# A change to a kernel

A Trainium2 kernel in raw Bass. Each change is traced through the code before it is run; then its result is given, and at the end why.

## The inputs

From the reference program:

~~~python
D_MODEL = 1024
BATCH = 1
SEQ = 512
DEPTH = 1
PLE_DIM = 256
MIX_WIDTH = D_MODEL
ATTN_WIDTH = MIX_WIDTH // 2
SGU_WIDTH = MIX_WIDTH - ATTN_WIDTH
HEAD_DIM = 64
N_ATTN_HEADS = ATTN_WIDTH // HEAD_DIM
N_SGU_GROUPS = 4
SGU_GROUP_DIM = SGU_WIDTH // N_SGU_GROUPS
SGU_CHUNK = 128
DILATION_PAIRS = ((128, 1), (512, 4), (2048, 16))
QBLK = 128
D_FF = ((8 * D_MODEL + 3 * 256 - 1) // (3 * 256)) * 256
PROJ_COLS = 3 * ATTN_WIDTH + 2 * SGU_WIDTH
EPS = 1e-6
NEG = -1e30
DEPTH_2 = 2
N_MIXERS = 2
N_A_LAYERS = (DEPTH_2 + 1) // 2
N_B_LAYERS = DEPTH_2 // 2
Q_BLOCK = 128
SB_HEADS = 16
SB_HEAD_DIM = D_MODEL // SB_HEADS
DSA_HEADS = 16
DSA_LATENT = 128
DSA_V_DIM = D_MODEL // DSA_HEADS
IDX_HEADS = 8
IDX_DIM = 64
TOPK_MAX = 256
DSA_IN = DSA_HEADS * DSA_LATENT + DSA_LATENT + IDX_HEADS * IDX_DIM + IDX_DIM + IDX_HEADS
NUM_BUCKETS = 32
MAX_DISTANCE = 128
FFN_DIM = 2816
CONV_W = 3
RMS_EPS = 1e-6
NEG_2 = -1e30
_drawn_inputs = setup_inputs
def setup_inputs(seed=0):
    out = dict(first_inputs(seed))
    for name, value in second_inputs(seed + 1).items():
        if name != "x":
            out[name + "_2"] = value
    return out
def setup_inputs(seed=0):
    import zlib
    import numpy as np
    out = dict(_drawn_inputs(seed))
    spreads = {}
    factors = {'sgu_ln_g': 3.478,
     'sgu_ln_b': 6.822,
     'b_pe_gate': 8.0,
     'ada_b_2': 6.372,
     'norm_mix_2': 6.356,
     'norm_ffn_2': 4.896,
     'dsa_q_norm_2': 8.0,
     'dsa_k_norm_2': 8.0,
     'rel_bias_2': 5.067,
     'ffn_conv_b_2': 8.0}
    for name, (base, spread) in spreads.items():
        noise = np.random.default_rng([zlib.crc32(name.encode()), seed]).standard_normal(out[name].shape)
        drawn = base * np.exp(spread * noise) if base else spread * noise
        out[name] = __import__('jax').numpy.asarray(drawn.astype(out[name].dtype))
    for name, factor in factors.items():
        out[name] = (out[name] * factor).astype(out[name].dtype)
    return out
~~~

## The kernel

This version passes the check below. Parts that the changes do not touch are left out, as marked.

~~~python
from contextlib import ExitStack
import math
import numpy as np
import concourse.bass as bass
from concourse import mybir
F32 = mybir.dt.float32
F32R = mybir.dt.float32r
BF16 = mybir.dt.bfloat16
U32 = mybir.dt.uint32
ACT = mybir.ActivationFunctionType
ALU = mybir.AluOpType
P = 128
S = 512
D = 1024
DC = D // P
# ... lines 16 to 20 left out
FC = FF // P
# ... lines 22 to 32 left out
SPLIT = 2
X_PARTS = 4
# ... lines 35 to 37 left out
PHASES = [("z", 4), ("u", 4), ("q", 4), ("k", 4), ("v", 4), ("out1", 8), ("gu1", 2 * FC), ("down1", FC),
          ("pe_proj", 2), ("pe_gate", 8),
          ("bq", 8), ("bk", 8), ("bv", 8), ("out2", 8), ("gu2", 2 * FC), ("down2", FC),
          ("qi", 4), ("ki", 1), ("lat", 1), ("dq", 16), ("uv", 1), ("out3", 8), ("gu3", 2 * FC), ("down3", FC)]
START, _n = {}, 0
for _name, _count in PHASES:
    START[_name] = _n
    _n += _count
N_BLOCKS = _n
COUNT = dict(PHASES)
TILES = [("z", "act", 4), ("u", "act", 4), ("q", "act", 4), ("k", "act", 4), ("v", "act", 4), ("out1", "act", 8),
         ("gu1", "dve", 44), ("pe_proj", "act", 8), ("pe_gate", "act", 8), ("bq", "act", 8), ("bk", "act", 8),
         ("bv", "act", 8), ("out2", "x", 8), ("gu2", "dve", 44), ("qi", "act", 4), ("ki", "act", 1),
         ("lat", "act", 1), ("dq", "act", 16), ("uv", "act", 8), ("out3", "x", 8), ("gu3", "dve", 44)]
FREED, _t = {}, {"act": 0, "dve": 0, "x": 0}
for _name, _eng, _count in TILES:
    FREED[_name] = (_eng, dict(_t))
    _t[_eng] += _count
FREED["end"] = ("act", dict(_t))
SPLITS = [("pre_mix", 8), ("sgu", 4), ("attn", 4), ("pre_ffn", 8), ("down1", FC), ("p", 2), ("pe_gate", 8), ("mix0", 8),
          ("battn", 8), ("ffn0", 8), ("down2", FC), ("mix1", 8), ("dattn", 8), ("ffn1", 8), ("down3", FC)]
SPLIT_AT, _n = {}, 0
# ... lines 60 to 65 stand in the diff
NORM_CHUNKS = {name: sum(groups) for name, groups in NORM_GROUPS.items()}
SQUARE_AT, GROUP_AT, ADDED_AT, _k, _g = {}, {}, {}, 0, 0
for _name, _groups in NORM_GROUPS.items():
    SQUARE_AT[_name], GROUP_AT[_name], ADDED_AT[_name] = _k, _g, _k - _g
    _k, _g = _k + sum(_groups), _g + len(_groups)
def square_place(name, c):
    before = 0
    for g, size in enumerate(NORM_GROUPS[name]):
# ... lines 74 to 76 left out
X_AT = {"post_mix": 0, "post_ffn": 8, "pe_gate": 16, "out2": 24, "down2": 32, "out3": 40, "down3": 48}
T_AT = {"pre_mix": 0, "sgu": 8, "attn": 12, "pre_ffn": 16, "mix0": 24, "ffn0": 32, "mix1": 40, "ffn1": 48}
# ... lines 79 to 81 left out
VEC, _n = {}, 0
for _name, _count in VECS:
    VEC[_name] = _n
    _n += _count
N_VECS = _n
CONSTS = ["ident", "ones", "neg_ones", "neg_suffix", "upper", "causal", "strict"]
def two_blocks(nc, x_in, p_in, vecs_in, stream_in, ada_in, consts_in, bias_in, onehot_in, rel_in, wi_in,
# ... lines 89 to 92 left out
    def sem(name):
        return ctx.enter_context(nc.semaphore(name))
    with ctx:
        x = sb("x", [P, DC, S])
        a_hi = sb("a_hi", [P, DC, S], F32R)
        a_lo = sb("a_lo", [P, DC, S], F32R)
# ... lines 99 to 102 left out
        tmp = sb("tmp", [P, 4, S])
        y = sb("y", [P, DC, S])
        bias = sb("bias", [P, DC, S])
# ... lines 106 to 159 left out
        def mod(layer, which, c):
            return mods[:, layer * MOD + which * DC + c:layer * MOD + which * DC + c + 1]
        def f32(ap):
            return ap.bitcast(F32)
        raw_landed = [sem(f"raw_landed{j}") for j in range(RAW)]
        zeroed = sem("zeroed")
        split_begun = sem("split_begun")
        high_ready = sem("high_ready")
        split_ready = sem("split_ready")
        block_done = sem("block_done")
        banks_free = {"act": sem("banks_free_act"), "dve": sem("banks_free_dve")}
        down_done = sem("down_done")
        down_taken = sem("down_taken")
        vecs_landed, consts_landed, bias_landed = sem("vecs_landed"), sem("consts_landed"), sem("bias_landed")
        x_landed = [sem(f"x_landed{j}") for j in range(X_PARTS)]
        rows_landed, cond_landed, p_landed, wi_landed = sem("rows_landed"), sem("cond_landed"), sem("p_landed"), sem("wi_landed")
        onehot_landed = sem("onehot_landed")
# ... lines 177 to 183 stand in the diff
        mixed_ready, mixed_step, sgu_ready = sem("mixed_ready"), sem("mixed_step"), sem("sgu_ready")
        post_step = sem("post_step")
        silu_ready, conv_base, conv_step, hidden_ready = sem("silu_ready"), sem("conv_base"), sem("conv_step"), sem("hidden_ready")
        cond_ready, ada_done, ada_copied, mods_ready = sem("cond_ready"), sem("ada_done"), sem("ada_copied"), sem("mods_ready")
        ada_landed = [sem(f"ada_landed{j}") for j in range(4)]
        pe_ready, gate_ready, gate_step = sem("pe_ready"), sem("gate_ready"), sem("gate_step")
        index_init = sem("index_init")
        rel_row, rel_copied, rel_stored, tables_landed = sem("rel_row"), sem("rel_copied"), sem("rel_stored"), sem("tables_landed")
        out_stored = sem("out_stored")
        wi_split, wi_ready, wi_taken = sem("wi_split"), sem("wi_ready"), sem("wi_taken")
        relu_ready, index_ready, index_added = sem("relu_ready"), sem("index_ready"), sem("index_added")
        qsq_ready, qsum_ready, qrms_ready = sem("qsq_ready"), sem("qsum_ready"), sem("qrms_ready")
        k_diag_ready, k_rstd_ready, k_scaled = sem("k_diag_ready"), sem("k_rstd_ready"), sem("k_scaled")
        lat_split, uv_ready, selected, top_step = sem("lat_split"), sem("uv_ready"), sem("selected"), sem("top_step")
        def freed(name, n):
            eng, before = FREED[name]
# ... lines 200 to 205 stand in the diff
            pe.wait_ge(banks_free["dve"], 4 + before["dve"])
        def pe_three_passes(pe, o, lhs_hi, lhs_lo, rhs_hi, rhs_lo, start, stop, **kw):
# ... lines 208 to 232 stand in the diff
                        pe_tile(pe, name, j, r * 4 + j)
                done = n // 4 * 4
            for i in range(done, n):
                pe_tile(pe, name, i % 4, i)
        def pe_token_tiles(pe, name, halves=1):
            pe_begin(pe, name)
            for h in range(halves):
                for b in range(4):
                    i = 4 * h + b
                    s = (START[name] + i) % SPLIT
                    pe.wait_ge(split_ready, START[name] + i + 1)
                    for t in range(TT):
                        if h and b == 0:
                            pe.wait_ge(*freed(name, t + 1))
                        for k2 in range(2):
                            k = 2 * b + k2
# ... lines 249 to 255 stand in the diff
            return (bank[0] if name in ("post_ffn", "mix1") else bank[4])[:, 0:TT]
        def pe_sum_group(pe, name, g):
            size, before = NORM_GROUPS[name][g], sum(NORM_GROUPS[name][:g])
            if size > 1:
# ... lines 260 to 262 left out
            for t in range(TT):
                m = pe.matmul(sum_columns(name)[:, t:t + 1], square_sum[:, (GROUP_AT[name] + g) % 2, t * P:(t + 1) * P], ones[:, 0:1],
                              start=g == t == 0, stop=g == len(NORM_GROUPS[name]) - 1, skip_group_check=True)
# ... lines 266 to 269 left out
        def pe_norm(pe, name, first=0):
            for g in range(first, len(NORM_GROUPS[name])):
                pe_sum_group(pe, name, g)
            pe_spread(pe, name)
        def pe_down(pe, name, n, norm=None):
            def chunk(j, i, start=False, stop=False):
# ... lines 276 to 282 stand in the diff
                    m = pe_three_passes(pe, bank[c][:], w_hi[:, s, c * P:(c + 1) * P], w_lo[:, s, c * P:(c + 1) * P],
                                        hi, lo, start, stop, skip_group_check=True)
                    if stop and c < DC - 1:
                        m.then_inc(down_done, 1)
                    elif c == (3 if start else DC - 1):
# ... lines 288 to 297 left out
        def attention(name, heads):
            sems = {k: sem(f"{name}_{k}") for k in
                    ("scores", "scaled", "masked", "exp", "rden", "normed", "turned", "copied", "out", "evac")}
# ... lines 301 to 307 left out
        def pe_attention(pe, sems, units, queries, keys, values, probs, mask, evacuated, read="masked"):
            n = len(units)
            for step in range(n + 4):
                if step < n:
                    h, i = units[step]
                    cols = P * (i + 1)
                    if step >= 3:
                        pe.wait_ge(sems[read], step - 2)
# ... lines 316 to 339 left out
        def dve_attention(v, sems, units, tables, base, low=None, scaled=False):
            for step in range(len(units) + 5):
                if low is not None and step >= 5 and units[step - 5][0] % 2 and units[step - 5][1] == TT - 1:
                    low(v, units[step - 5][0] // 2)
                if step < len(units):
# ... lines 345 to 347 left out
                    v.wait_ge(sems["scaled" if scaled else "scores"], u + 1)
                    if u >= 4 and not scaled:
                        v.wait_ge(sems["turned"], u - 3)
                    v.tensor_tensor_reduce(tmp[:, u % 4, 0:cols], (tmp[:, u % 4, :] if scaled else bank[u % 3])[:, 0:cols], tables(h, cols),
                                           -1.0, 3e38, ALU.add, ALU.min, neg_max[:, base + u:base + u + 1]).then_inc(sems["masked"], 1)
# ... lines 353 to 361 left out
        def act_attention(a, sems, units, probs, base, evacuate, scale=None):
            late = scale is not None
            for step in range(len(units) + 3 + late):
                if late and step < len(units):
# ... lines 366 to 371 left out
                    a.activation(tmp[:, u % 4, 0:cols], bank[u % 3][:, 0:cols], ACT.Copy, scale=scale(h, i)).then_inc(sems["scaled"], 1)
# ... lines 373 to 393 left out
        b_z, b_neg, b_exp, b_ln, b_sp, b_hi, b_lo, b_e, b_a, b_out, b_evac = (
            sem(f"b_{k}") for k in ("scores", "neg_abs", "exp", "ln", "softplus", "high", "low", "logits", "weights", "out", "evac"))
# ... lines 396 to 458 left out
        def dve_stick(v):
            for h in range(B_HEADS):
# ... lines 461 to 466 left out
                for k, n in enumerate(B_ORDER):
                    v.wait_ge(b_ln, 3 * h + k + 1)
                    v.scalar_tensor_tensor(soft_buf(h, n), b_bank(h, n)[:, 0:B_COLS[n]], 0.0, soft_buf(h, n),
                                           ALU.max, ALU.add).then_inc(b_sp, 1)
# ... lines 471 to 474 left out
        def dve_low_of_bank(v, name, c, b):
            v.wait_ge(hi_ready, SPLIT_AT[name] + c + 1)
            v.tensor_tensor(a_lo[:, c, :], b[:], f32(a_hi[:, c, :]), ALU.subtract).then_inc(lo_ready, 1)
        def act_stick(a):
            for step in range(B_HEADS + 3):
                if step < B_HEADS:
# ... lines 481 to 484 left out
                    for k, n in enumerate(B_ORDER):
                        a.wait_ge(b_exp, 3 * h + k + 1)
                        a.activation(soft_buf(h, n), soft_buf(h, n), ACT.Ln, bias=1.0).then_inc(b_ln, 1)
# ... lines 488 to 499 left out
        def act_squares(a, name, srcs, waits):
            for c, src in enumerate(srcs):
                a.wait_ge(*waits(c))
                act_square(a, name, c, src)
# ... lines 504 to 517 left out
        def act_rms(a, name):
            a.wait_ge(inverse_step, 5 * inverse_index(name) + 1)
            a.activation(rms[:, 0, :], rms[:, 1, :], ACT.Sqrt).then_inc(rms_ready, 1)
        def dve_inverse(v, steps, sums, width, rms_done, n):
            mean, r, a, b = (steps[:, k, :] for k in range(1, 5))
            v.tensor_scalar(mean, sums, 1.0 / width, EPS, ALU.mult, ALU.add).then_inc(inverse_step, 1)
# ... lines 524 to 530 left out
            v.scalar_tensor_tensor(mean, b, 1.5, r, ALU.add, ALU.mult).then_inc(inverse_step, 1)
            v.wait_ge(inverse_step, 5 * n + 5)
        def dve_diag(v, name, add=True):
            s = NORM_INDEX[name]
            if add:
                dve_add_squares(v, name)
            v.wait_ge(group_used, GROUP_AT[name] + len(NORM_GROUPS[name]))
# ... lines 538 to 540 left out
        def dve_add_square(v, name, c):
            g, place, added = square_place(name, c)
            if place:
# ... lines 544 to 547 left out
                v.tensor_tensor(group, group, squares[:, added % 2, :], ALU.add).then_inc(sq_added, 1)
        def dve_add_squares(v, name):
            for c in range(NORM_CHUNKS[name]):
                dve_add_square(v, name, c)
# ... lines 552 to 569 stand in the diff
                if shift is None:
                    a.activation(a_hi[:, first + c, :], tmp[:, c % 4, :], ACT.Copy).then_inc(hi_ready, 1)
                else:
                    a.activation(a_hi[:, first + c, :], tmp[:, c % 4, :], ACT.Identity, bias=shift(c)).then_inc(hi_ready, 1)
        first_hi, first_lo = lat_hi[:], lat_lo[:]
        def act_split_first_hidden(a, name):
            if name == "down1":
                a.wait_ge(*freed("gu1", 2))
            else:
                a.wait_ge(hidden_ready, 2 + FC * (name == "down3") + 1)
            a.activation(first_hi, big[:, 0, :], ACT.Copy).then_inc(hi_ready, 1)
        def dve_split_first_hidden(v, name):
            v.wait_ge(hi_ready, SPLIT_AT[name] + 1)
            v.tensor_tensor(first_lo, big[:, 0, :], f32(first_hi), ALU.subtract).then_inc(lo_ready, 1)
        def act_split_hidden(a, name):
            for t in range(1, FC):
                if t == 1:
                    a.wait_ge(block_done, START[name])
                if t >= 5:
                    a.wait_ge(block_done, START[name] + t - 3)
                if name == "down1":
                    a.wait_ge(*freed("gu1", 2 * t + 2))
                else:
                    a.wait_ge(hidden_ready, 2 + FC * (name == "down3") + t + 1)
                a.activation(a_hi[:, t % 4, :], big[:, t, :], ACT.Copy).then_inc(hi_ready, 1)
        def dve_split_hidden(v, name):
            for t in range(1, FC):
                v.wait_ge(hi_ready, SPLIT_AT[name] + t + 1)
                v.tensor_tensor(a_lo[:, t % 4, :], big[:, t, :], f32(a_hi[:, t % 4, :]), ALU.subtract).then_inc(lo_ready, 1)
        def wait_down(e, n, c):
            if c < DC - 1:
                e.wait_ge(down_done, (DC - 1) * n + c + 1)
            else:
                e.wait_ge(block_done, START[("down1", "down2", "down3")[n]] + FC)
        block = ctx.enter_context(nc.Block())
        @block.sync
        def _(sp):
            for j in range(X_PARTS):
                part = slice(j * DC // X_PARTS, (j + 1) * DC // X_PARTS)
                sp.dma_start(x[:, part, :], x_in[:, part, :]).then_inc(x_landed[j], 16)
# ... lines 610 to 615 left out
            with sp.Fori(1, N_BLOCKS // RAW) as r:
                for j in range(RAW):
                    load(j, r * RAW + j)
            for b in range(N_BLOCKS // RAW * RAW, N_BLOCKS):
# ... lines 620 to 625 left out
        def _(pool):
            def split(j, s, b, turn, wait=True):
                pool.wait_ge(raw_landed[j], turn * 16 + 16)
                if wait:
                    pool.wait_ge(block_done, b - (SPLIT - 1))
                pool.sem_inc(split_begun, 1)
# ... lines 632 to 637 stand in the diff
                    for j in range(first, first + RAW):
                        split(j % RAW, j % SPLIT, r * RAW + j, r + j // RAW)
                for b in range(first + turns * RAW, end):
                    split(b % RAW, b % SPLIT, b, b // RAW)
            pool.memset(big[64:P, 0:A_HEADS:2, :], 0.0).then_inc(zeroed, 1)
            pool.wait_ge(zeroed, 1)
            pool.memset(big[0:64, 1:A_HEADS:2, :], 0.0).then_inc(zeroed, 1)
# ... lines 645 to 657 stand in the diff
                    pool.wait_ge(b_hi, 3 * h + (1, 2, 0).index(n) + 1)
# ... lines 659 to 675 stand in the diff
            pe.wait_ge(z_normed, 2 * 16 + TT)
            pe.wait_ge(ws_masked, 1)
            for g in range(GROUPS):
                if g == 3:
# ... lines 680 to 684 left out
            pe_tiles(pe, "k")
            pe_token_tiles(pe, "v")
            pe_norm(pe, "sgu")
            pe.wait_ge(*freed("v", 4))
            pe.wait_ge(mixed_step, 4)
            pe.wait_ge(zeroed, 2)
            pe_attention(pe, a_sems, a_units,
                         lambda h, i: big[:, h, i * P:(i + 1) * P],
                         lambda h, cols: big[:, 16 + h // 2, 0:cols],
# ... lines 694 to 710 stand in the diff
                for t in range(4):
                    pe.wait_ge(*freed("pe_proj", 4 * b + t - 3))
                    for k in range(2):
                        o = (2 * t + k) * P
                        m = pe_three_passes(pe, bank[t][:], w_hi[:, s, o:o + P], w_lo[:, s, o:o + P],
                                            a_hi[:, 4 + k, :], a_lo[:, 4 + k, :], k == 0, k == 1)
# ... lines 717 to 736 stand in the diff
                for k in range(DC):
                    m = pe_three_passes(pe, bank[7][:, t * 8:(t + 1) * 8], a_hi[:, k, t * P:(t + 1) * P],
                                        a_lo[:, k, t * P:(t + 1) * P], wi_hi[:, k, :], wi_lo[:, k, :], k == 0, k == DC - 1)
            m.then_inc(wi_ready, 1)
            def index_scores(n):
# ... lines 742 to 748 left out
                pe.matmul(bank[(4, 6)[n % 2]][:, 0:cols], big[:, 16 + h // 2, i * P:(i + 1) * P], tmp[:, 2 + h % 2, 0:cols],
                          start=True, stop=True).then_inc(index_ready, 1)
            def head_sum(m):
                pe.wait_ge(qsq_ready, m + 1)
                for t in range(TT):
                    p = pe.matmul(head_sums[:, m * TT + t:m * TT + t + 1], tmp[:, m % 2, t * P:(t + 1) * P], ones[:, 0:1],
# ... lines 755 to 769 left out
            s = START["uv"] % SPLIT
            pe.wait_ge(split_ready, START["uv"] + 1)
# ... lines 772 to 782 left out
            pe.wait_ge(inverse_step, 5 * 10 + 1)
            pe_attention(pe, d_sems, d_units,
                         lambda h, i: big[:, h, i * P:(i + 1) * P],
                         lambda h, cols: k_lat[:, 0:cols],
# ... lines 787 to 796 stand in the diff
            a.activation(dst, bank[n % 4][:], func, **kw).then_inc(banks_free["act"], 1)
        def act_query_pair(a, name, c, scale):
            a.wait_ge(block_done, START[name] + c + 1)
            for half in range(2):
                rows = slice(64 * half, 64 * half + 64)
                m = a.activation(big[rows, 2 * c + half, :], bank[c % 4][rows, :], ACT.Copy, scale=scale)
            m.then_inc(banks_free["act"], 1)
        def ada_load(a, n, m):
            a.dma_start(y_flat[:, m * D:(m + 1) * D], ada_in[bass.ds(n, 1)].rearrange("o p k -> (o p) k")).then_inc(ada_landed[m], 16)
        def act_conv(a, layer):
            phase = "gu2" if layer == 0 else "gu3"
            a.preload_act_table(ACT.Silu)
            def turn(r, split=False):
                for jj in range(2):
                    a.wait_ge(hidden_ready, layer * FC + jj + 1 + 2 * r)
                    for g in range(2):
                        n = 2 * jj + g
                        col = VEC["conv"] + (layer * FC + jj) * 8 + 4 * g
                        a.wait_ge(block_done, START[phase] + n + 1 + 4 * r)
                        a.activation(tmp[:, n, :], bank[n][:], ACT.Identity, bias=vecs[:, bass.ds(r * 16 + (col + 3), 1)],
# ... lines 817 to 819 left out
                    a.activation(tmp[:, 2 * jj, :], tmp[:, 2 * jj, :], ACT.Silu).then_inc(silu_ready, 1)
                    if split and jj == 0:
# ... lines 822 to 824 left out
            turn(FC // 2 - 1, split=True)
# ... lines 826 to 828 left out
        def act_x_squares(a, name, update):
            act_squares(a, name, [x[:, c, :] for c in range(DC)], lambda c: (x_ready, X_AT[update] + c + 1))
        def act_stream_squares(a, name, n, tile_ready, done):
            for c in range(DC):
                tile_ready(c)
                b = bank[c % n][:]
                act_square(a, name, c, b)
                a.activation(y[:, c, :], b, ACT.Copy).then_inc(done, 1)
# ... lines 837 to 842 stand in the diff
            a.dma_start(sgu_b[:], sgu_b_in.partition_broadcast(P)).then_inc(rows_landed, 16)
            a.dma_start(bs[:].rearrange("p g i -> p (g i)"), bs_in.partition_broadcast(P)).then_inc(rows_landed, 16)
            a.dma_start(ws[:], ws_in).then_inc(rows_landed, 16)
            a.dma_start(cond[:], c_in.partition_broadcast(P)).then_inc(cond_landed, 16)
# ... lines 847 to 856 stand in the diff
            for n in range(2):
                a.activation(y_flat[0:D_HEADS, n * (SPAN // 2):(n + 1) * (SPAN // 2)], bank[6 + n][0:D_HEADS, 0:SPAN // 2],
                             ACT.Copy).then_inc(rel_copied, 1)
            a.wait_ge(rel_copied, 2)
            a.dma_start(scratch, y_flat[0:D_HEADS, 0:SPAN]).then_inc(rel_stored, 16)
            for t in range(TT):
                act_tile(a, "z", t, START["z"] + 3, big[:, 16 + t, :], ACT.Gelu_apprx_tanh)
            for c in range(4):
                act_tile(a, "u", c, START["u"] + c, big[:, 12 + c, :], ACT.Gelu_apprx_tanh)
# ... lines 866 to 871 left out
            a.activation(z_rstd[:], z_rstd[:], ACT.Sqrt).then_inc(z_std, 1)
# ... lines 873 to 888 left out
            act_squares(a, "attn", [big[:, c, :] for c in range(4)], lambda c: (a_sems["evac"], c + 1))
            act_rms(a, "attn")
            act_high(a, "attn", 4)
            act_stream_squares(a, "post_mix", 4, lambda c: a.wait_ge(block_done, START["out1"] + c + 1), banks_free["act"])
# ... lines 893 to 897 left out
            def silu_turn(r, split=False):
                for jj in range(2):
# ... lines 900 to 902 left out
                    a.wait_ge(block_done, START["gu1"] + 2 * jj + 1 + 4 * r)
                    a.activation(tmp[:, 2 * jj, :], bank[2 * jj][:], ACT.Silu).then_inc(silu_ready, 1)
# ... lines 905 to 911 left out
            for k in range(2):
                a.activation(a_hi[:, 4 + k, :], big[:, 22 + k, :], ACT.Copy).then_inc(hi_ready, 1)
# ... lines 914 to 916 left out
            for c in range(DC):
                if c % 4 < 3:
                    a.wait_ge(pe_ready, 3 * (c // 4) + c % 4 + 1)
                else:
                    a.wait_ge(block_done, START["pe_proj"] + c // 4 + 1)
                a.activation(big[:, c, :], bank[c % 4][:], ACT.Copy).then_inc(banks_free["act"], 1)
            for c in range(DC):
                a.wait_ge(x_ready, X_AT["post_ffn"] + c + 1)
                a.activation(a_hi[:, c, :], x[:, c, :], ACT.Copy).then_inc(hi_ready, 1)
            for c in range(DC):
                if c >= 4:
                    a.wait_ge(x_ready, X_AT["pe_gate"] + c - 3)
                act_tile(a, "pe_gate", c, START["pe_gate"] + c, tmp[:, c % 4, :], ACT.Sigmoid, bias=vec("b_pe_gate", c))
# ... lines 930 to 944 left out
            for c in range(DC):
                a.wait_ge(b_evac, 2 * c + 2)
                a.activation(a_hi[:, c, :], big[:, 2 * c, :], ACT.Copy).then_inc(hi_ready, 1)
# ... lines 948 to 960 left out
                act_tile(a, "qi", c, START["qi"] + c, big[:, 16 + c, :])
            a.wait_ge(block_done, START["ki"] + 1)
            a.activation(tmp[0:64, 2, :], bank[0][0:64, :], ACT.Copy)
            a.activation(tmp[64:P, 3, :], bank[0][64:P, :], ACT.Copy).then_inc(banks_free["act"], 1)
# ... lines 965 to 967 left out
            def head_square(m):
# ... lines 969 to 972 left out
                a.activation(tmp[:, m % 2, :], bank[m % 4][:], ACT.Square).then_inc(qsq_ready, 1)
                if m == 0:
                    a.activation(lat_hi[:], bank[0][:], ACT.Copy).then_inc(lat_split, 1)
                a.activation(k_lat[:] if m == 0 else big[:, m - 1, :], bank[m % 4][:], ACT.Copy).then_inc(banks_free["act"], 1)
# ... lines 977 to 983 left out
            for m in range(1, D_HEADS + 1):
                head_square(m)
                if m == 1:
                    a.wait_ge(inverse_step, 5 * 9 + 1)
                    a.activation(rms[:, 0, :], rms[:, 1, :], ACT.Sqrt).then_inc(qrms_ready, 1)
# ... lines 989 to 991 left out
            a.activation(q_rms[:, 0, :], q_rms[:, 1, :], ACT.Sqrt).then_inc(qrms_ready, 1)
            a.wait_ge(selected, 4)
            for h in range(2):
                for t in range(TT):
                    if h == 0 or t < 3:
                        a.wait_ge(uv_ready, 4 * h + t + 1)
                    else:
                        a.wait_ge(block_done, START["uv"] + 1)
                    a.activation(big[:, 16 + 2 * t + h, :], bank[t][:], ACT.Copy).then_inc(banks_free["act"], 1)
            def d_evacuate(a, c):
                a.activation(a_hi[:, c, :], bank[6 + c % 2][:], ACT.Copy).then_inc(hi_ready, 1)
# ... lines 1003 to 1010 left out
        def dve_post_norm(v, name, n, norm=None):
            g = "ln_" + name
            for c in range(DC + 1):
                if c < DC:
                    v.scalar_tensor_tensor(tmp[:, c % 4, :], y[:, c, :], vec(g, c), rstd_bank[:], ALU.mult, ALU.mult).then_inc(post_step, 1)
                if c >= 1:
                    v.wait_ge(post_step, DC * n + c)
                    v.tensor_tensor(x[:, c - 1, :], x[:, c - 1, :], tmp[:, (c - 1) % 4, :], ALU.add).then_inc(x_ready, 1)
# ... lines 1019 to 1022 left out
        def dve_ada(v, n, m, part):
            w = y_flat[:, m * D:(m + 1) * D]
            v.tensor_tensor_reduce(w, w, cond[:], 1.0, 0.0, ALU.mult, ALU.add, ada_part[:, part:part + 1]).then_inc(ada_done, 1)
        def dve_conv(v, layer):
            phase = "gu2" if layer == 0 else "gu3"
            def turn(r, split=False):
                for jj in range(2):
                    for g in range(2):
# ... lines 1031 to 1033 left out
                        v.scalar_tensor_tensor(tmp[:, n, 1:S], bank[n][:, 0:S - 1], vecs[:, bass.ds(r * 16 + (col + 1), 1)],
                                               tmp[:, n, 1:S], ALU.mult, ALU.add).then_inc(conv_step, 1)
                        v.wait_ge(conv_step, layer * 2 * FC + n + 1 + 4 * r)
                        v.scalar_tensor_tensor(tmp[:, n, 2:S], bank[n][:, 0:S - 2], vecs[:, bass.ds(r * 16 + col, 1)],
                                               tmp[:, n, 2:S], ALU.mult, ALU.add).then_inc(banks_free["dve"], 1)
# ... lines 1039 to 1041 left out
                    v.tensor_tensor(big[:, bass.ds(r * 2 + jj, 1), :].rearrange("p o s -> p (o s)"), tmp[:, 2 * jj, :],
                                    tmp[:, 2 * jj + 1, :], ALU.mult).then_inc(hidden_ready, 1)
# ... lines 1044 to 1048 left out
        def dve_residual(v, update, layer, which, ready, n, norm=None):
            for c in range(DC):
                ready(c)
                v.scalar_tensor_tensor(x[:, c, :], bank[c % n][:], mod(layer, which, c), x[:, c, :], ALU.mult,
                                       ALU.add).then_inc(x_ready, 1)
# ... lines 1054 to 1058 left out
        def _(v):
# ... lines 1060 to 1077 left out
            v.tensor_scalar(z_rstd[:], z_mv[:, :, 1], EPS, None, ALU.add).then_inc(z_step, 16)
# ... lines 1079 to 1081 left out
            for n in range(16):
                t, g = n // 4, n % 4
                zg = big[:, 16 + t, g * P:(g + 1) * P]
                v.tensor_scalar(zg, zg, z_mv[:, n, 0:1], z_rstd[:, n:n + 1], ALU.subtract, ALU.mult).then_inc(z_normed, 1)
# ... lines 1086 to 1089 left out
            for t in range(TT):
                zt = big[:, 16 + t, :].rearrange("p (g i) -> p g i", g=GROUPS)
                v.wait_ge(z_step, 33 + t + 1)
                v.tensor_tensor(zt, zt, sgu_b[:].unsqueeze(1).broadcast_to([P, GROUPS, P]), ALU.add).then_inc(z_normed, 1)
            for g in range(GROUPS):
                v.wait_ge(mixed_ready, g + 1)
                v.tensor_tensor(tmp[:, g, :].rearrange("p (t i) -> p t i", t=TT), bank[5 + g % 3][:].rearrange("p (t i) -> p t i", t=TT),
                                bs[:, g, :].unsqueeze(1).broadcast_to([P, TT, P]), ALU.add).then_inc(mixed_step, 1)
# ... lines 1098 to 1100 left out
                v.tensor_tensor(big[:, 12 + g, :], big[:, 12 + g, :], tmp[:, g, :], ALU.mult).then_inc(sgu_ready, 1)
# ... lines 1102 to 1108 left out
            v.wait_ge(block_done, START["out1"])
            dve_scale_split(v, "sgu", "sgu", 4, lambda c: big[:, 12 + c, :], lambda c: vec("sgu_out_norm", c), first=4)
            v.wait_ge(bias_landed, 16)
            dve_attention(v, a_sems, a_units, lambda h, cols: bias[:, h, S - cols:S], 0)
# ... lines 1113 to 1118 left out
            def product_turn(r, split=False):
                for jj in range(2):
                    v.wait_ge(silu_ready, jj + 1 + 2 * r)
                    v.wait_ge(block_done, START["gu1"] + 2 * jj + 2 + 4 * r)
                    v.tensor_tensor(big[:, bass.ds(r * 2 + jj, 1), :].rearrange("p o s -> p (o s)"), tmp[:, 2 * jj, :],
                                    bank[2 * jj + 1][:], ALU.mult).then_inc(banks_free["dve"], 2)
# ... lines 1125 to 1137 left out
            v.tensor_tensor(mods[:], mods[:], vec("ada_b_2", 0, 2 * MOD), ALU.add).then_inc(mods_ready, 1)
# ... lines 1139 to 1146 left out
            for k in range(2):
                v.wait_ge(hi_ready, SPLIT_AT["p"] + k + 1)
                v.tensor_tensor(a_lo[:, 4 + k, :], big[:, 22 + k, :], f32(a_hi[:, 4 + k, :]), ALU.subtract).then_inc(lo_ready, 1)
            dve_diag(v, "post_ffn")
            dve_post_norm(v, "post_ffn", 1)
            for c in range(DC):
                v.wait_ge(hi_ready, SPLIT_AT["pe_gate"] + c + 1)
                v.tensor_tensor(a_lo[:, c, :], x[:, c, :], f32(a_hi[:, c, :]), ALU.subtract).then_inc(lo_ready, 1)
            for c in range(DC):
                v.wait_ge(*freed("pe_gate", c + 1))
                v.tensor_tensor(tmp[:, c % 4, :], tmp[:, c % 4, :], big[:, c, :], ALU.mult).then_inc(gate_step, 1)
                v.wait_ge(gate_step, c + 1)
                v.tensor_tensor(x[:, c, :], x[:, c, :], tmp[:, c % 4, :], ALU.add).then_inc(x_ready, 1)
                if c:
                    dve_add_square(v, "mix0", c - 1)
            dve_add_square(v, "mix0", DC - 1)
            dve_diag(v, "mix0", add=False)
            v.wait_ge(mods_ready, 5)
            dve_scale_split(v, "mix0", "mix0", DC, lambda c: x[:, c, :], lambda c: gains[:, 0, c:c + 1], lambda c: mod(0, 0, c))
            dve_stick(v)
            for c in range(DC):
                v.wait_ge(hi_ready, SPLIT_AT["battn"] + c + 1)
                v.tensor_tensor(a_lo[:, c, :], big[:, 2 * c, :], f32(a_hi[:, c, :]), ALU.subtract).then_inc(lo_ready, 1)
            dve_residual(v, "out2", 0, 2, lambda c: v.wait_ge(block_done, START["out2"] + c + 1), 4, "ffn0")
            dve_diag(v, "ffn0", add=False)
            dve_scale_split(v, "ffn0", "ffn0", DC, lambda c: x[:, c, :], lambda c: gains[:, 1, c:c + 1], lambda c: mod(0, 3, c))
            dve_conv(v, 0)
            dve_split_hidden(v, "down2")
            dve_residual(v, "down2", 0, 5, lambda c: wait_down(v, 1, c), 8, "mix1")
            dve_diag(v, "mix1", add=False)
            dve_scale_split(v, "mix1", "mix1", DC, lambda c: x[:, c, :], lambda c: gains[:, 2, c:c + 1], lambda c: mod(1, 0, c))
            v.wait_ge(wi_landed, 16)
            v.tensor_copy(wi_hi[:].rearrange("p k h -> p (k h)"), wi_raw[:]).then_inc(wi_split, 1)
            v.wait_ge(wi_split, 1)
            v.tensor_tensor(wi_lo[:].rearrange("p k h -> p (k h)"), wi_raw[:], f32(wi_hi[:]).rearrange("p k h -> p (k h)"),
                            ALU.subtract).then_inc(wi_split, 1)
            v.memset(tmp[64:P, 2, :], 0.0).then_inc(index_init, 1)
            v.memset(tmp[0:64, 3, :], 0.0).then_inc(index_init, 1)
            for i in range(1, TT):
                v.memset(big[:, 20 + i, 0:i * P], 0.0).then_inc(index_init, 1)
                v.tensor_copy(big[:, 20 + i, i * P:(i + 1) * P], causal).then_inc(index_init, 1)
            v.tensor_copy(not_selected[:, 0, 0:P], causal).then_inc(selected, 1)
            v.tensor_scalar(kq_gain[:], vec("dsa_k_norm_2", 0), vec("dsa_q_norm_2", 0), D_LAT ** -0.5, ALU.mult, ALU.mult).then_inc(lat_split, 1)
            def index_add(n):
# ... lines 1191 to 1198 left out
                v.scalar_tensor_tensor(big[:, 20 + i, 0:cols], probs_t[:, n % 4, 0:cols], wi[:, i, h:h + 1], big[:, 20 + i, 0:cols],
                                       ALU.mult, ALU.add).then_inc(index_added, 1)
# ... lines 1201 to 1219 left out
            v.tensor_tensor(lat_lo[:], k_lat[:], f32(lat_hi[:]), ALU.subtract).then_inc(lat_split, 1)
# ... lines 1221 to 1233 left out
            dve_attention(v, d_sems, d_units, lambda h, cols: (y if h < 8 else bias)[:, h % 8, cols - 1::-1], n_stat // 2,
                          low=lambda v, c: dve_low_of_bank(v, "dattn", c, bank[6 + c % 2]),
                          scaled=True)
            dve_residual(v, "out3", 1, 2, lambda c: v.wait_ge(block_done, START["out3"] + c + 1), 4, "ffn1")
# ... lines 1238 to 1286 left out
        "out1": tile_blocks(a["w_out"][0]), "gu1": pair_blocks(a["w_gate_up"][0]), "down1": a["w_down"][0].reshape(FC, P, D),
        "pe_proj": a["w_pe_proj"][0].reshape(2, P, 2, 4, P).transpose(2, 1, 3, 0, 4).reshape(2, P, BLOCK),
        "pe_gate": tile_blocks(a["w_pe_gate"][0]),
        "bq": tile_blocks(sb_in[:, 0:D]), "bk": tile_blocks(sb_in[:, D:2 * D]), "bv": token_blocks(sb_in[:, 2 * D:3 * D]),
        "out2": tile_blocks(a["sb_w_out_2"][0]),
        "gu2": pair_blocks(a["ffn_w_up_2"][0]), "down2": a["ffn_w_down_2"][0].reshape(FC, P, D),
        "qi": tile_blocks(dsa[:, o2:o3]), "ki": tile_blocks(np.concatenate([ki, ki], axis=1)), "lat": tile_blocks(dsa[:, o1:o2]),
        "dq": tile_blocks(dsa[:, 0:o1]), "uv": a["dsa_w_uv_2"][0].transpose(1, 0, 2).reshape(1, P, BLOCK),
        "out3": tile_blocks(a["dsa_w_out_2"][0]),
# ... lines 1296 to 1337 left out
~~~

## The check

Each version is built for the chip and then run in the instruction-level simulator with its race detector on. The run must end, and the outputs must be finite and agree with the reference within bounds. A version can fail by a data race, a semaphore race, a deadlock, NaN or inf, wrong values, a read of memory that it has not written, or a refusal by the build. The simulator fills memory that was never written with NaN and refuses most reads of bytes that still belong to an earlier tile.

## Change 1, to the kernel above

~~~diff
--- before.py
+++ after.py
@@ -60,6 +60,12 @@
 for _name, _count in SPLITS:
     SPLIT_AT[_name] = _n
     _n += _count
+POOL_LOWS = ["pre_mix", "pre_ffn", "mix0", "ffn0", "mix1", "ffn1"]
+POOL_AT = {name: DC // 2 * n for n, name in enumerate(POOL_LOWS)}
+LOW_AT, _n = {}, 0
+for _name, _count in SPLITS:
+    LOW_AT[_name] = _n
+    _n += _count // 2 if _name in POOL_LOWS else _count
 NORM_GROUPS = {"pre_mix": (7, 1), "sgu": (4,), "attn": (3, 1), "post_mix": (7, 1), "pre_ffn": (2, 2, 2, 1, 1),
                "post_ffn": (2, 2, 2, 1, 1), "mix0": (7, 1), "ffn0": (7, 1), "mix1": (2, 2, 2, 1, 1), "ffn1": (7, 1)}
 NORM_INDEX = {name: n for n, name in enumerate(NORM_GROUPS)}
@@ -177,7 +183,7 @@
         masks_ready = sem("masks_ready")
         sq_ready, sq_added, group_used = sem("sq_ready"), sem("sq_added"), sem("group_used")
         rms_ready, inverse_step, diag_ready, rstd_ready = sem("rms_ready"), sem("inverse_step"), sem("diag_ready"), sem("rstd_ready")
-        scaled_ready, hi_ready, lo_ready = sem("scaled_ready"), sem("hi_ready"), sem("lo_ready")
+        scaled_ready, hi_ready, lo_ready, lo_pool_ready = sem("scaled_ready"), sem("hi_ready"), sem("lo_ready"), sem("lo_pool_ready")
         x_ready = sem("x_ready")
         z_step, z_std, z_normed = sem("z_step"), sem("z_std"), sem("z_normed")
         ws_masked = sem("ws_masked")
@@ -200,6 +206,10 @@
             if eng == "x":
                 return x_ready, X_AT[name] + n
             return banks_free[eng], 4 + before[eng] + n
+        def low_done(name, c):
+            if name not in POOL_LOWS:
+                return lo_ready, LOW_AT[name] + c + 1
+            return (lo_pool_ready, POOL_AT[name] + c // 2 + 1) if c % 2 else (lo_ready, LOW_AT[name] + c // 2 + 1)
         def pe_begin(pe, name):
             before = FREED[name][1]
             pe.wait_ge(banks_free["act"], 4 + before["act"])
@@ -208,25 +218,27 @@
             pe.matmul(o, lhs_hi, rhs_hi, start=start, stop=False, **kw)
             pe.matmul(o, lhs_hi, rhs_lo, start=False, stop=False, **kw)
             return pe.matmul(o, lhs_lo, rhs_hi, start=False, stop=stop, **kw)
-        def pe_tile(pe, name, j, i, chunks_from=None, first_bank=0):
+        def pe_tile(pe, name, j, i, split=None, first_bank=0):
             s = (START[name] + j) % SPLIT
             pe.wait_ge(split_ready, START[name] + 1 + i)
             counter, value = freed(name, i - 3)
             pe.wait_ge(counter, value)
             order = (4, 5, 6, 7, 0, 1, 2, 3) if name == "out1" else range(DC)
             for n, k in enumerate(order):
-                if chunks_from is not None:
-                    pe.wait_ge(lo_ready, chunks_from + n + 1)
+                if split == "attn":
+                    pe.wait_ge(*low_done("sgu" if n < 4 else "attn", n % 4))
+                elif split is not None:
+                    pe.wait_ge(*low_done(split, n))
                 m = pe_three_passes(pe, bank[(j + first_bank) % 4][:], w_hi[:, s, k * P:(k + 1) * P], w_lo[:, s, k * P:(k + 1) * P],
                                     a_hi[:, k, :], a_lo[:, k, :], n == 0, n == DC - 1)
             m.then_inc(block_done, 1)
-        def pe_tiles(pe, name, chunks_from=None):
+        def pe_tiles(pe, name, split=None):
             n = COUNT[name]
             pe_begin(pe, name)
-            if chunks_from is not None:
+            if split is not None:
                 for j in range(4):
-                    pe_tile(pe, name, j, j, chunks_from if j == 0 else None)
-            done = 4 if chunks_from is not None else 0
+                    pe_tile(pe, name, j, j, split if j == 0 else None)
+            done = 4 if split is not None else 0
             if (n - done) // 4 > 1:
                 with pe.Fori(done // 4, n // 4) as r:
                     for j in range(4):
@@ -249,7 +261,7 @@
                             hi, lo = w_hi[:, s, k2 * S:(k2 + 1) * S], w_lo[:, s, k2 * S:(k2 + 1) * S]
                             xh, xl = a_hi[:, k, t * P:(t + 1) * P], a_lo[:, k, t * P:(t + 1) * P]
                             if name == "z" and t == 0:
-                                pe.wait_ge(lo_ready, SPLIT_AT["pre_mix"] + k + 1)
+                                pe.wait_ge(*low_done("pre_mix", k))
                             m = pe_three_passes(pe, bank[t][:], xh, xl, hi, lo, k == 0, k == DC - 1)
                     m.then_inc(block_done, 1)
         def sum_columns(name):
@@ -276,7 +288,7 @@
                 hi, lo = (first_hi, first_lo) if start else (a_hi[:, j, :], a_lo[:, j, :])
                 s = (START[name] + j) % SPLIT
                 pe.wait_ge(split_ready, START[name] + 1 + i)
-                pe.wait_ge(lo_ready, SPLIT_AT[name] + 1 + i)
+                pe.wait_ge(lo_ready, LOW_AT[name] + 1 + i)
                 for c in (4, 5, 6, 7, 0, 1, 2, 3) if start else range(DC):
                     if start and c == 0:
                         pe_begin(pe, {"down1": "pe_proj", "down2": "qi", "down3": "end"}[name])
@@ -552,18 +564,22 @@
         def dve_write_diag(v):
             return v.tensor_tensor(diag[:], ident.unsqueeze(1).broadcast_to([P, TT, P]),
                                    rms[:, 1, :].unsqueeze(2).broadcast_to([P, TT, P]), ALU.mult)
+        def write_low(e, sem_done, split, c, shift=None, first=0):
+            e.wait_ge(hi_ready, SPLIT_AT[split] + c + 1)
+            hi, lo = f32(a_hi[:, first + c, :]), a_lo[:, first + c, :]
+            if shift is None:
+                e.tensor_tensor(lo, tmp[:, c % 4, :], hi, ALU.subtract).then_inc(sem_done, 1)
+            else:
+                e.scalar_tensor_tensor(lo, tmp[:, c % 4, :], shift(c), hi, ALU.add, ALU.subtract).then_inc(sem_done, 1)
         def dve_scale_split(v, name, split, chunks, srcs, gain, shift=None, first=0):
+            shared = split in POOL_LOWS
             for c in range(chunks + 1):
                 if c < chunks:
+                    if shared and c in (5, 7):
+                        v.wait_ge(*low_done(split, c - 4))
                     v.scalar_tensor_tensor(tmp[:, c % 4, :], srcs(c), gain(c), rstd_bank[:], ALU.mult, ALU.mult).then_inc(scaled_ready, 1)
-                if c >= 1:
-                    e = c - 1
-                    v.wait_ge(hi_ready, SPLIT_AT[split] + e + 1)
-                    hi, lo = f32(a_hi[:, first + e, :]), a_lo[:, first + e, :]
-                    if shift is None:
-                        v.tensor_tensor(lo, tmp[:, e % 4, :], hi, ALU.subtract).then_inc(lo_ready, 1)
-                    else:
-                        v.scalar_tensor_tensor(lo, tmp[:, e % 4, :], shift(e), hi, ALU.add, ALU.subtract).then_inc(lo_ready, 1)
+                if c >= 1 and not (shared and (c - 1) % 2):
+                    write_low(v, lo_ready, split, c - 1, shift, first)
         def act_high(a, name, chunks, shift=None, first=0):
             for c in range(chunks):
                 a.wait_ge(scaled_ready, T_AT[name] + c + 1)
@@ -632,6 +648,9 @@
                 pool.tensor_scalar(w_hi[:, s, :], raw[:, j, :], 1.0, 1.0, ALU.mult, ALU.mult).then_inc(high_ready, 1)
                 pool.wait_ge(high_ready, b + 1)
                 pool.tensor_tensor(w_lo[:, s, :], raw[:, j, :], f32(w_hi[:, s, :]), ALU.subtract).then_inc(split_ready, 1)
+            def pool_lows(name, shift=None):
+                for c in range(1, DC, 2):
+                    write_low(pool, lo_pool_ready, name, c, shift)
             def split_stream(first, end):
                 turns = (end - first) // RAW
                 with pool.Fori(0, turns) as r:
@@ -645,13 +664,17 @@
             pool.wait_ge(zeroed, 2)
             for b in range(SPLIT):
                 split(b, b, b, 0, wait=False)
-            split_stream(SPLIT, START["bq"] + SPLIT)
+            pool_lows("pre_mix")
+            split_stream(SPLIT, START["gu1"] + SPLIT)
+            pool_lows("pre_ffn")
+            split_stream(START["gu1"] + SPLIT, START["bq"] + SPLIT)
             pool.wait_ge(x_ready, X_AT["pe_gate"] + DC)
             pool.wait_ge(split_ready, START["bq"] + SPLIT)
             pool.memset(big[64:P, 0:B_HEADS:2, :], 0.0).then_inc(zeroed, 1)
             pool.wait_ge(zeroed, 3)
             pool.memset(big[0:64, 1:B_HEADS:2, :], 0.0).then_inc(zeroed, 1)
             pool.wait_ge(zeroed, 4)
+            pool_lows("mix0", lambda c: mod(0, 0, c))
             split_stream(START["bq"] + SPLIT, START["out2"] + SPLIT)
             for h in range(B_HEADS):
                 for n in (1, 2, 0):
@@ -659,17 +682,23 @@
                     if h >= 2 and n == 1:
                         pool.wait_ge(b_e, 3 * (h - 1))
                     pool.tensor_tensor(sp_low(h, n), soft_buf(h, n), f32(sp_high(h, n)), ALU.subtract).then_inc(b_lo, 1)
-            split_stream(START["out2"] + SPLIT, N_BLOCKS)
+            split_stream(START["out2"] + SPLIT, START["gu2"] + SPLIT)
+            pool_lows("ffn0", lambda c: mod(0, 3, c))
+            split_stream(START["gu2"] + SPLIT, START["qi"] + SPLIT)
+            pool_lows("mix1", lambda c: mod(1, 0, c))
+            split_stream(START["qi"] + SPLIT, START["gu3"] + SPLIT)
+            pool_lows("ffn1", lambda c: mod(1, 3, c))
+            split_stream(START["gu3"] + SPLIT, N_BLOCKS)
         @block.tensor
         def _(pe):
             pe.wait_ge(masks_ready, 4)
+            pe_norm(pe, "pre_mix")
             pe.wait_ge(onehot_landed, 32)
             big_flat = big[:].rearrange("p c s -> p (c s)")
             for n in range(2):
                 m = pe.matmul(bank[6 + n][0:D_HEADS, 0:SPAN // 2], big_flat[0:BUCKETS, 20 * S + SPAN:20 * S + SPAN + D_HEADS],
                               big_flat[0:BUCKETS, 20 * S + n * (SPAN // 2):20 * S + (n + 1) * (SPAN // 2)], start=True, stop=True)
             m.then_inc(rel_row, 1)
-            pe_norm(pe, "pre_mix")
             pe_token_tiles(pe, "z")
             pe_tiles(pe, "u")
             pe_tiles(pe, "q")
@@ -694,17 +723,17 @@
                          lambda h, j: big[:, 8 + j, h * A_HD:(h + 1) * A_HD],
                          lambda u: y[:, u % 4, :], None, lambda c: (a_sems["evac"], c + 1))
             pe_norm(pe, "attn")
-            pe_tiles(pe, "out1", SPLIT_AT["sgu"])
+            pe_tiles(pe, "out1", "attn")
             pe_norm(pe, "post_mix")
             pe_norm(pe, "pre_ffn")
-            pe_tiles(pe, "gu1", SPLIT_AT["pre_ffn"])
+            pe_tiles(pe, "gu1", "pre_ffn")
             pe_down(pe, "down1", 0, norm="post_ffn")
             for g in range(2, 5):
                 pe_sum_group(pe, "post_ffn", g)
             pe.wait_ge(down_taken, 8)
             pe.wait_ge(inverse_step, 5 * NORM_INDEX["post_ffn"] + 1)
             pe_begin(pe, "pe_proj")
-            pe.wait_ge(lo_ready, SPLIT_AT["p"] + 2)
+            pe.wait_ge(*low_done("p", 1))
             for b in range(2):
                 s = (START["pe_proj"] + b) % SPLIT
                 pe.wait_ge(split_ready, START["pe_proj"] + b + 1)
@@ -717,20 +746,20 @@
                     m.then_inc(*((pe_ready, 1) if t < 3 else (block_done, 1)))
                     if b == 0 and t == 1:
                         pe_spread(pe, "post_ffn")
-            pe_tiles(pe, "pe_gate", SPLIT_AT["pe_gate"])
+            pe_tiles(pe, "pe_gate", "pe_gate")
             pe_norm(pe, "mix0")
-            pe_tiles(pe, "bq", SPLIT_AT["mix0"])
+            pe_tiles(pe, "bq", "mix0")
             pe_tiles(pe, "bk")
             pe_token_tiles(pe, "bv", 2)
             pe.wait_ge(*freed("bv", 8))
             pe.wait_ge(zeroed, 4)
             pe_stick(pe)
-            pe_tiles(pe, "out2", SPLIT_AT["battn"])
+            pe_tiles(pe, "out2", "battn")
             pe_norm(pe, "ffn0")
-            pe_tiles(pe, "gu2", SPLIT_AT["ffn0"])
+            pe_tiles(pe, "gu2", "ffn0")
             pe_down(pe, "down2", 1, norm="mix1")
             pe_norm(pe, "mix1", 2)
-            pe_tiles(pe, "qi", SPLIT_AT["mix1"])
+            pe_tiles(pe, "qi", "mix1")
             pe_tiles(pe, "ki")
             pe.wait_ge(wi_split, 2)
             for t in range(TT):
@@ -787,10 +816,10 @@
                          lambda h, j: big[:, 16 + 2 * j + h // 8, 64 * (h % 8):64 * (h % 8) + 64],
                          lambda u: probs_t[:, u % 4, :],
                          lambda i, cols: not_selected[:, i, 0:cols],
-                         lambda c: (lo_ready, SPLIT_AT["dattn"] + c + 1), read="scaled")
-            pe_tiles(pe, "out3", SPLIT_AT["dattn"])
+                         lambda c: low_done("dattn", c), read="scaled")
+            pe_tiles(pe, "out3", "dattn")
             pe_norm(pe, "ffn1")
-            pe_tiles(pe, "gu3", SPLIT_AT["ffn1"])
+            pe_tiles(pe, "gu3", "ffn1")
             pe_down(pe, "down3", 2)
         def act_tile(a, name, n, b, dst, func=ACT.Copy, **kw):
             a.wait_ge(block_done, b + 1)
@@ -837,6 +866,10 @@
         @block.scalar
         def _(a):
             a.dma_start(consts[:], consts_in).then_inc(consts_landed, 16)
+            a.sem_inc(banks_free["act"], 4)
+            a.sem_inc(banks_free["dve"], 4)
+            a.sem_inc(hidden_ready, 2)
+            act_squares(a, "pre_mix", [x[:, c, :] for c in range(DC)], lambda c: (x_landed[c * X_PARTS // DC], 16))
             a.dma_start(big[0:BUCKETS, 20:22, :].rearrange("p c s -> p (c s)")[:, 0:SPAN], onehot_in).then_inc(onehot_landed, 16)
             a.dma_start(big[0:BUCKETS, 20:22, :].rearrange("p c s -> p (c s)")[:, SPAN:SPAN + D_HEADS], rel_in).then_inc(onehot_landed, 16)
             a.dma_start(sgu_g[:], sgu_g_in.partition_broadcast(P)).then_inc(rows_landed, 16)
@@ -847,10 +880,6 @@
             a.dma_start(wi_raw[:], wi_in).then_inc(wi_landed, 16)
             a.dma_start(bias[:], bias_in).then_inc(bias_landed, 16)
             a.dma_start(big[:, 22:24, :], p_in).then_inc(p_landed, 16)
-            a.sem_inc(banks_free["act"], 4)
-            a.sem_inc(banks_free["dve"], 4)
-            a.sem_inc(hidden_ready, 2)
-            act_squares(a, "pre_mix", [x[:, c, :] for c in range(DC)], lambda c: (x_landed[c * X_PARTS // DC], 16))
             act_rms(a, "pre_mix")
             act_high(a, "pre_mix", DC)
             a.wait_ge(rel_row, 1)
~~~

### Trace

1. Hunks in order.
 - Tables: `POOL_LOWS`, `POOL_AT`, `LOW_AT`. A new semaphore `lo_pool_ready`, and `low_done(name, c)`.
 - `pe_tile`, `pe_tiles`, the z tiles and `pe_down`: waits on `lo_ready` with `SPLIT_AT` become `low_done` or `LOW_AT`.
 - `write_low` takes an engine. `dve_scale_split` leaves odd chunks of the six shared splits to Pool and waits at c = 5 and 7.
 - Pool: `pool_lows`, six calls, `split_stream` cut into more ranges.
 - Tensor: `pe_norm("pre_mix")` moves ahead of the one-hot matmuls; callers pass names; `pe_proj` and `dattn` use `low_done`.
 - Scalar: the three `sem_inc` and the pre_mix squares move ahead of the one-hot and later loads.
 - Buffers: `tmp`, `a_hi`, `a_lo`, `mods`; banks 4, 6, 7.

2. Counts. `POOL_AT` gives 0, 4, 8, 12, 16, 20. `LOW_AT` runs pre_mix 0 (adds 4), sgu 4, attn 8, pre_ffn 12 (adds 4), down1 16, and so on. For pre_mix, c=0 gives `lo_ready` 1, c=6 gives 4, c=1 gives `lo_pool_ready` 1, c=7 gives 4. DVE makes four increments and Pool four. "out1" reads "sgu" 0–3 then "attn" 0–3, thresholds 5–8 and 9–12, matching its order (4,5,6,7,0,1,2,3). `pe_down` uses `LOW_AT[name] + 1 + i` on a full split. The counts agree, and each of the two semaphores has one incrementing engine.

3. Could the Pool order deadlock? Starts: gu1 28, bq 104, out2 128, gu2 136, qi 202, gu3 233. For pre_ffn, Pool first splits up to block 29. That block waits `block_done` 28, meaning all of out1 is finished. Pool then takes the lows, for which ACT and DVE need only x and the norm. PE needs blocks 28 and 29 for gu1 tiles 0 and 1, and tile 0 needs the lows; block 30 comes after the lows. At c=5 DVE waits for Pool chunk 1, whose `hi_ready` comes from ACT after `scaled_ready` 18. That chain does not return to DVE's chunk 5. gu2, qi and gu3 have the same form: block 203 waits `block_done` 202, all of down2. For mix0, blocks 104 and 105 are split before the memsets and lows. No cycle appears.

4. Does cutting `split_stream` disturb slots? Inside the loop the slot is `j % SPLIT` and the block `r * RAW + j`. All cut points, 30, 106, 130, 138, 204 and 235, feed j directly; the first five are even and 235 is odd, with j carrying the parity. The value of RAW stands in left-out lines, but the old version used the same expression with j running over RAW consecutive values, so the same parity condition on RAW applies. Nothing new follows from the printed lines.

5. Early reordering. ACT's squares need x, whose loads are on SP, and PE's sums need `ones` from consts. PE's pre_mix sums use `bank[4]` columns, whereas the one-hot matmuls use `bank[6]` and `bank[7]`. ACT waits `rel_row` only after `act_high`, and PE issues that matmul after the norm without needing `act_high`. This closes without a cycle.

6. Operands. Pool's `tensor_tensor` and `scalar_tensor_tensor` read `tmp`, `a_hi`, `mods` and write `a_lo`, all SBUF. The Trainium skill's PSUM page bars GpSimd only from PSUM, which is not touched here. `mods` on Pool: DVE waits `mods_ready` 5, then scales, ACT waits `scaled_ready`, and Pool waits `hi_ready`, so the read is ordered.

7. Reuse of `tmp` inside `dve_scale_split`. c=4 overwrites slot 0 after DVE's own low of chunk 0; c=5 waits Pool chunk 1; c=6 follows DVE's low of chunk 2; c=7 waits Pool chunk 3. Slots 1 and 3 are thus guarded within the loop. At the last trip, c=8, `(c - 1) % 2` is 1, so DVE does nothing: it no longer waits `hi_ready` for chunk 7, nor for Pool's low of chunk 7. Chunk 7 lives in `tmp[:, 3, :]`. Pool's chunk 5, in slot 1, is also outstanding.

8. What writes `tmp` next after each shared split? For pre_mix, DVE's `tmp[:, g, :]` write waits `mixed_ready`, from PE after z, whose t == 0 chunks wait all eight lows; closed. For pre_ffn, ACT's Silu waits `block_done` for gu1 tile 0, which waited all lows; closed. ffn0's and ffn1's conv writes also wait `block_done` of gu2 or gu3; closed. For mix0 the next use follows bq; part of `dve_stick` is left out, so nothing is claimed there.

9. mix1: does a wait stand before the next write? The printed lines run without a gap: `dve_scale_split(v, "mix1", ...)`, `v.wait_ge(wi_landed, 16)`, `tensor_copy ... then_inc(wi_split, 1)`, `v.wait_ge(wi_split, 1)`, a subtract into `wi_lo`, `v.memset(tmp[64:P, 2, :], 0.0)`, `v.memset(tmp[0:64, 3, :], 0.0)`. `wi_landed` is a DMA started early by ACT, and `wi_split` is DVE's own. Slot 2 holds chunk 6, whose low DVE writes at c=7 after `hi_ready`, and the `wi_split` wait covers that low, so that memset is safe. Slot 3 holds chunk 7. Its readers are ACT's `act_high` c=7 and Pool's `write_low` c=7, and neither has any edge to the memset.

10. Might an earlier wait cover it? DVE's last foreign waits in mix1 are Pool chunk 3 (`lo_pool_ready` 18) and `hi_ready` for chunk 6. Both precede the reads of chunk 7. Moreover ACT cannot begin chunk 7 until DVE's `scaled_ready` for it. So on partitions 0–63, slot 3 is overwritten with zeros while ACT or Pool may still be reading it. Before the change DVE's own low of chunk 7 waited `hi_ready`, and the `wi_split` wait covered that low ahead of the memset; the change removed both orders. The Trainium skill's overview says engines run in parallel and only semaphores order them.

11. Forecast. Counts, Pool progress and the other `tmp` reuses close. The unordered overwrite of `tmp[0:64, 3, :]` after mix1 stands on every schedule, so the race detector should report it. Wrong q-index inputs could follow from it, but the race is met first.

Verdict before the run: it fails with a data race (chance of passing: 4 in 100).

### Result

The version was refused by the build.

~~~text
ValueError: I-280: Engine Pool is invalid for TensorScalarPtr instruction. Must be DVE. A scalar_tensor_tensor runs only on the Vector engine (DVE), and the compiler refuses the program. Use nc.vector.scalar_tensor_tensor
  line 641, in two_blocks: @block.gpsimd
  line 677, in _: pool_lows("mix0", lambda c: mod(0, 0, c))
  line 653, in pool_lows: write_low(pool, lo_pool_ready, name, c, shift)
  line 573, in write_low: e.scalar_tensor_tensor(lo, tmp[:, c % 4, :], shift(c), hi, ALU.add, ALU.subtract).then_inc(sem_done, 1)
~~~

## Trying a fix

The build refuses `e.scalar_tensor_tensor` on Pool (I-280, DVE only). `pool_lows("mix0", ...)` passes a shift, so `write_low` takes its second branch with `e` as Pool; ffn0, mix1 and ffn1 make the same slip. pre_mix and pre_ffn have no shift and use `tensor_tensor`. Sharing the shifted branch set it off. Pool needs the same two roundings from `tensor_tensor`: add the shift into the float32 `tmp` slot after ACT's `hi_ready`, wait for that write, then subtract. An intermediate in F32R `a_lo` could lose bits. Undoing the shifted sharing would drop the change's aim. Separately, step 9's hazard remains: the memset of `tmp[0:64, 3, :]` lacks an edge from mix1 chunk 7, so DVE must wait for Pool's low first.

~~~diff
--- before.py
+++ after.py
@@ -185,4 +185,5 @@
         rms_ready, inverse_step, diag_ready, rstd_ready = sem("rms_ready"), sem("inverse_step"), sem("diag_ready"), sem("rstd_ready")
         scaled_ready, hi_ready, lo_ready, lo_pool_ready = sem("scaled_ready"), sem("hi_ready"), sem("lo_ready"), sem("lo_pool_ready")
+        lo_shifted = sem("lo_shifted")
         x_ready = sem("x_ready")
         z_step, z_std, z_normed = sem("z_step"), sem("z_std"), sem("z_normed")
@@ -651,5 +652,9 @@
             def pool_lows(name, shift=None):
                 for c in range(1, DC, 2):
-                    write_low(pool, lo_pool_ready, name, c, shift)
+                    if shift is not None:
+                        pool.wait_ge(hi_ready, SPLIT_AT[name] + c + 1)
+                        pool.tensor_tensor(tmp[:, c % 4, :], tmp[:, c % 4, :], shift(c).broadcast_to([P, S]), ALU.add).then_inc(lo_shifted, 1)
+                        pool.wait_ge(lo_shifted, POOL_AT[name] - POOL_AT["mix0"] + c // 2 + 1)
+                    write_low(pool, lo_pool_ready, name, c)
             def split_stream(first, end):
                 turns = (end - first) // RAW
@@ -1211,4 +1216,5 @@
                             ALU.subtract).then_inc(wi_split, 1)
             v.memset(tmp[64:P, 2, :], 0.0).then_inc(index_init, 1)
+            v.wait_ge(*low_done("mix1", DC - 1))
             v.memset(tmp[0:64, 3, :], 0.0).then_inc(index_init, 1)
             for i in range(1, TT):
~~~

Pool keeps every odd chunk and uses only `tensor_tensor`. `lo_shifted` reaches 4, 8, 12 and 16 over the four shifted splits, matching its waits. `hi_ready` precedes the write in place, and DVE's slot reuse already waits for Pool's low. The memset wait reaches `lo_pool_ready` 20; Pool's path there needs down2, not the memset. Risks are the innermost broadcast on Pool, one more semaphore, and a reuse of `tmp` in left-out lines. A pass is likely. Chance of passing: 77 in 100.

The patched version passed the check.

The run confirms that the build accepts the broadcast `tensor_tensor` on Pool and that the patched order passes; it was not run on a chip. The patch cures the fault for the check. It gives up the fused shift on Pool, and DVE may now run beside Pool's last mix1 low only up to the memset of `tmp[0:64, 3, :]`. The memset wait was not tested alone, so no run proves its need. The second `hi_ready` wait in `write_low` is redundant for shifted chunks.

## Why change 1 failed

The deciding rule comes from the build's message: a `scalar_tensor_tensor` runs only on the Vector engine, whatever its operands. Before the change DVE alone issued that line, inside `dve_scale_split`, so the shifted branch was legal. The order missing ahead of the memset of `tmp[0:64, 3, :]` is a separate matter, which rests on the code: no run showed that race.

On a chip. The build refuses this version, so no program exists and nothing reaches a chip.

The trace in hindsight. Step 6 went wrong. It listed "Pool's `tensor_tensor` and `scalar_tensor_tensor`" and tested only whether their operands lie in PSUM and whether the read of `mods` is ordered. Whether Pool may issue the second instruction at all was assumed. The printed code gave a cue to ask: the compute lines printed for Pool before the change use `tensor_scalar`, `tensor_tensor` and `memset`, and none is a `scalar_tensor_tensor`. The bar itself came with the message.

Steps 7, 9 and 10 found a missing order that the patched version adds. Step 11 forecast that race as the first failure, although a build refusal precedes any run.

To carry over. When a helper's engine becomes a parameter, check for every call, with its optional arguments, that the new engine may issue each instruction in the branch taken; on Pool a `scalar_tensor_tensor` is refused by the build, whatever memory its operands are in.
